# A change to a kernel

A Trainium2 kernel in Tile. Each change is traced through the code before it is run; then its result is given, and at the end why.

## The inputs

From the reference program:

~~~python
D_MODEL = 1024
BATCH = 1
SEQ = 256
DEPTH = 2
N_MIXERS = 2
N_A_LAYERS = (DEPTH + 1) // 2
N_B_LAYERS = DEPTH // 2
EPS = 1e-6
D_FF = ((8 * D_MODEL // 3 + 127) // 128) * 128
A_DK = 128
A_DV = 128
A_HEADS = D_MODEL // A_DK
A_CONV = 4
A_CHUNK = 64
B_HD = 64
B_HEADS = D_MODEL // B_HD
B_KV_HEADS = 4
B_WINDOW = 128
B_BLOCK = 128
DEPTH_2 = 1
N_META = 16
CHUNK = 128
META_PAD = (-N_META) % CHUNK
RET_HEADS = 8
RET_DK = 64
RET_DV = 128
RET_QK_W = RET_HEADS * RET_DK
RET_V_W = RET_HEADS * RET_DV
MLA_HEADS = 8
MLA_Q_RANK = 384
MLA_KV_RANK = 256
MLA_NOPE = 64
MLA_ROPE = 32
MLA_DV = 64
MLA_QK = MLA_NOPE + MLA_ROPE
D_FF_2 = ((-(-8 * D_MODEL // 3) + 255) // 256) * 256
ROPE_BASE = 10000.0
RMS_EPS = 1e-6
GN_EPS = 1e-5
SPLIT_SIZES = (RET_QK_W, RET_QK_W, RET_V_W, RET_V_W, MLA_Q_RANK, MLA_KV_RANK, MLA_ROPE, D_MODEL, D_MODEL)
SPLIT_IDX = tuple(int(s) for s in np.cumsum(SPLIT_SIZES)[:-1])
D_IN = int(sum(SPLIT_SIZES))
_drawn_inputs = setup_inputs
def setup_inputs(seed=0):
    out = dict(first_inputs(seed))
    for name, value in second_inputs(seed + 1).items():
        if name != "x":
            out[name + "_2"] = value
    return out
def setup_inputs(seed=0):
    import zlib
    import numpy as np
    out = dict(_drawn_inputs(seed))
    spreads = {}
    factors = {'ffn1_norm': 3.349,
     'ffn2_norm': 4.405,
     'a_out_norm': 4.481,
     'b_sinks': 2.785,
     'norm_mix_w_2': 3.897,
     'ret_gn_w_2': 8.0,
     'mla_q_norm_w_2': 8.0,
     'mla_kv_norm_w_2': 8.0,
     'norm_ffn_w_2': 13.318,
     'b_b_in': 4.777,
     'b_b_out': 4.677}
    for name, (base, spread) in spreads.items():
        noise = np.random.default_rng([zlib.crc32(name.encode()), seed]).standard_normal(out[name].shape)
        drawn = base * np.exp(spread * noise) if base else spread * noise
        out[name] = __import__('jax').numpy.asarray(drawn.astype(out[name].dtype))
    for name, factor in factors.items():
        out[name] = (out[name] * factor).astype(out[name].dtype)
    return out
~~~

## The kernel

This version passes the check below. Parts that the changes do not touch are left out, as marked.

~~~python
from contextlib import ExitStack
import numpy as np
import concourse.bass as bass
import concourse.tile as tile
from concourse import mybir
from concourse._compat import with_exitstack
F32 = mybir.dt.float32
F32R = mybir.dt.float32r
I32 = mybir.dt.int32
AF = mybir.ActivationFunctionType
ALU = mybir.AluOpType
AX = mybir.AxisListType
PSUM = bass.MemoryType.PSUM
P = 128
D = 1024
KD = 8
S = 256
NM = 16
ST = S + NM
FF = 2816
KF = 22
H = 8
# ... lines 23 to 47 left out
def _tables():
# ... lines 49 to 57 left out
    rot = np.zeros((P, P), np.float32)
# ... lines 59 to 76 left out
    put("cosT", np.tile(np.cos(ar).T, (4, 1)).astype(np.float32))
    put("sinT", np.tile(np.sin(ar).T, (4, 1)).astype(np.float32))
    rel = (pos[None, :S] - pos[:, None]).astype(np.float32)
# ... lines 80 to 91 left out
def _tiles(w, cols):
    k = w.shape[0] // P
    return [np.ascontiguousarray(w[:, c].reshape(k, P, -1).transpose(1, 0, 2)).reshape(P, -1) for c in cols]
def _cat(parts):
    return np.ascontiguousarray(np.concatenate(parts, axis=1))
def _layout(inp):
    inp = {k: np.asarray(v) for k, v in inp.items()}
    ar = np.arange
    def blk(o, n, w=P):
        return [ar(o + w * j, o + w * j + w) for j in range(n)]
    out = {}
    out["xt"] = np.ascontiguousarray(inp["x"][0].T.reshape(KD, P, S).transpose(1, 0, 2)).reshape(P, -1)
    out["mt"] = np.ascontiguousarray(inp["meta_tokens_2"].T.reshape(KD, P, NM).transpose(1, 0, 2)).reshape(P, -1)
    for f in (1, 2):
        for l in range(2):
            gu = inp[f"ffn{f}_w_gu"][l]
            cols = [c for m in range(KF) for c in (ar(m * P, m * P + P), ar(FF + m * P, FF + m * P + P))]
            out[f"gu{f}{l}"] = _cat(_tiles(gu, cols))
            out[f"dn{f}{l}"] = _cat(_tiles(inp[f"ffn{f}_w_down"][l], blk(0, KD)))
    g, u = inp["w_ffn_gate_2"][0], inp["w_ffn_up_2"][0]
    out["gu30"] = _cat([t for a, b in zip(_tiles(g, blk(0, KF)), _tiles(u, blk(0, KF))) for t in (a, b)])
    out["dn30"] = _cat(_tiles(inp["w_ffn_down_2"][0], blk(0, KD)))
    w = inp["a_w_in"][0]
    out["aqk"] = _cat(_tiles(w, [c for h in range(H) for c in (ar(h * P, h * P + P), ar(D + h * P, D + h * P + P))]))
    out["av"] = _cat(_tiles(w, blk(2 * D, 8)))
    out["az"] = _cat(_tiles(w, blk(3 * D, 8)))
    out["aba"] = _cat(_tiles(w, [ar(4 * D, 4 * D + 16)]))
    wa = inp["a_w_out"][0]
    out["aout"] = _cat(_tiles(wa[:512], blk(0, KD)) + _tiles(wa[512:], blk(0, KD)))
    perm = np.concatenate([ar(((pr * 2 + hf) * 4 + gg) * 64, ((pr * 2 + hf) * 4 + gg) * 64 + 64)
                           for pr in range(2) for gg in range(4) for hf in range(2)])
    bcols = [c for c in blk(D, 4)] + [perm[j * P : j * P + P] for j in range(8)]
    out["bin"] = _cat(_tiles(inp["b_w_in"][0], bcols))
    wb = inp["b_w_out"][0][perm]
# ... lines 126 to 134 stand in the diff
    out["wuk"] = _cat(_tiles(inp["w_uk_2"][0], blk(0, 4)))
    out["wuv"] = _cat(_tiles(inp["w_uv_2"][0], [ar(512)]))
    out["wro"] = _cat(_tiles(inp["w_ret_out_2"][0], blk(0, KD)))
    out["wmo"] = _cat(_tiles(inp["w_mla_out_2"][0], blk(0, KD)))
    out["wo"] = _cat(_tiles(inp["w_o_2"][0], blk(0, KD)))
# ... lines 140 to 151 left out
    put("b_b_in", np.concatenate([bb[D:], bb[:D][perm]]))
    put("b_b_out", inp["b_b_out"][0])
    put("norm_mix_2", inp["norm_mix_w_2"][0])
    put("ret_gn", inp["ret_gn_w_2"][0])
    put("mla_q_norm", inp["mla_q_norm_w_2"][0])
    put("mla_kv_norm", inp["mla_kv_norm_w_2"][0])
    put("norm_ffn_2", inp["norm_ffn_w_2"][0])
    put("norm_final_2", inp["norm_final_w_2"])
    out["colv"] = cv
    rows = np.concatenate([inp["a_A_log"][0], inp["a_dt_bias"][0], inp["b_sinks"][0],
# ... lines 162 to 166 left out
def kernel_body(ctx: ExitStack, tc: tile.TileContext, dram: dict, out: bass.AP, dump=None):
    nc = tc.nc
    cp = ctx.enter_context(tc.tile_pool(name="cp", bufs=1))
    wp = ctx.enter_context(tc.tile_pool(name="wp", bufs=3))
    sp = ctx.enter_context(tc.tile_pool(name="sp", bufs=2))
    ps = ctx.enter_context(tc.tile_pool(name="ps", bufs=4, space=PSUM))
    pm = ctx.enter_context(tc.tile_pool(name="pm", bufs=4, space=PSUM))
# ... lines 174 to 177 left out
    def sb(pool, shape, tag, dt=F32, bufs=None):
        if bufs is None:
            return pool.tile(shape, dt, tag=tag, name=nm(tag))
        return pool.tile(shape, dt, tag=tag, name=nm(tag), bufs=bufs)
    def bank(pool, shape):
        return pool.tile(shape, F32, tag="bank", name=nm("bank"))
    def f32(ap):
        return ap.bitcast(F32)
    mm = nc.tensor.matmul
    V = nc.vector
    A = nc.scalar
# ... lines 189 to 191 left out
    XT = sb(cp, [P, KD, ST], "xt")
    X = [XT[:, k, :] for k in range(KD)]
# ... lines 194 to 197 left out
    rowv = sb(cp, [P, 48], "rowv")
# ... lines 199 to 205 left out
    def tab(name, rows=P):
        o, w = _TABS[name]
        return tabs[:rows, o : o + w]
    def col(name, j):
        o, _ = _COLS[name]
        return colv[:, o + j : o + j + 1]
# ... lines 212 to 214 left out
    ident = tab("ident")
    PIECE = 1024
    CHUNK = 2048
    class Stream:
        def __init__(self, name, piece=PIECE):
            self.ap = dram[name]
            self.total = self.ap.shape[1]
            self.psz = piece
            self.csz = CHUNK // piece * piece
            self.raw = {}
            self.part = {}
        def piece(self, j):
            if j in self.part:
                return self.part[j]
            c = j * self.psz // self.csz
            if c not in self.raw:
                n = min(self.csz, self.total - c * self.csz)
                raw = sb(wp, [P, CHUNK], "raw")
                nc.sync.dma_start(raw[:, :n], self.ap[:, c * self.csz : c * self.csz + n])
                self.raw[c] = raw
            raw = self.raw[c]
            o = j * self.psz - c * self.csz
            n = min(self.psz, self.total - j * self.psz)
            hi = sb(wp, [P, PIECE], "whi", F32R, bufs=4)
            lo = sb(wp, [P, PIECE], "wlo", F32R, bufs=4)
            A.copy(hi[:, :n], raw[:, o : o + n])
            V.tensor_tensor(lo[:, :n], raw[:, o : o + n], f32(hi[:, :n]), op=ALU.subtract)
            self.part[j] = (hi, lo)
            return hi, lo
        def at(self, off, w):
            j = off // self.psz
            assert (off + w - 1) // self.psz == j
            hi, lo = self.piece(j)
            o = off - j * self.psz
            return hi[:, o : o + w], lo[:, o : o + w]
    def lin(o, st, off, xs, w=P, n=S):
        last = len(xs) - 1
        for k, (xh, xl) in enumerate(xs):
            wh, wl = st.at(off + k * w, w)
            mm(o, wh, xh[:, :n], start=k == 0, stop=False)
            mm(o, wh, xl[:, :n], start=False, stop=False)
            mm(o, wl, xh[:, :n], start=False, stop=k == last)
    def split(src, hi, lo):
        A.copy(hi, src)
        V.tensor_tensor(lo, src, f32(hi), op=ALU.subtract)
    def rsq(v, sz):
        G.tensor_tensor(v, v, mhalf[:, :sz], op=ALU.pow)
    class Norm:
        def __init__(self):
            self.xs = []
            self.ssq = None
        def add(self, k, src, w, n=S):
# ... lines 267 to 272 left out
        def accum(self, acc, src, n):
# ... lines 274 to 279 left out
            G.tensor_tensor(acc[:, :n], q[:, :n], acc[:, :n], op=ALU.add)
            return acc
    def ssq_nat(b, ssq, n):
        for c in range((n + P - 1) // P):
            m = min(P, n - c * P)
            mm(b[:m, c : c + 1], ssq[:, c * P : c * P + m], ones[:, 0:1], start=True, stop=True)
    def rnorm_nat(ssq, denom, n=S):
        nt = (n + P - 1) // P
        b = bank(pm, [P, 512])
        ssq_nat(b, ssq, n)
        v = sb(sp, [P, 4], "rn", bufs=4)
        if n % P:
            V.memset(v, 1.0)
            V.tensor_scalar(v[:, : nt - 1], b[:, : nt - 1], 1.0 / denom, EPS, op0=ALU.mult, op1=ALU.add)
            V.tensor_scalar(v[: n % P, nt - 1 : nt], b[: n % P, nt - 1 : nt], 1.0 / denom, EPS, op0=ALU.mult, op1=ALU.add)
        else:
            V.tensor_scalar(v[:, :nt], b[:, :nt], 1.0 / denom, EPS, op0=ALU.mult, op1=ALU.add)
        rsq(v[:, :nt], nt)
        return v
    def row_bcast(v, n=S, tag="r"):
        b = bank(pm, [P, 512])
        for c in range((n + P - 1) // P):
            m = min(P, n - c * P)
            mm(b[:, c * P : c * P + m], v[:m, c : c + 1].to_broadcast([m, P]), ident[:m, :m], start=True, stop=True)
        r = sb(sp, [P, ST], tag, bufs=2 if tag == "r" else 1)
        V.tensor_copy(r[:, :n], b[:, :n])
# ... lines 306 to 312 stand in the diff
            for m in range(KF):
                pg = bank(ps, [P, S])
                lin(pg, gu, (2 * m) * D, norm.xs)
                pu = bank(ps, [P, S])
                lin(pu, gu, (2 * m + 1) * D, norm.xs)
                if m == 0:
                    r = rnorm(norm)
                g = sb(sp, [P, S], "ffg")
                V.tensor_tensor(g, pg, r[:, :S], op=ALU.mult)
                u = sb(sp, [P, S], "ffu")
                V.tensor_tensor(u, pu, r[:, :S], op=ALU.mult)
                A.activation(g, g, AF.Silu)
                V.tensor_tensor(u, g, u, op=ALU.mult)
                ah = sb(fp, [P, S], f"ah{m}", F32R)
                al = sb(fp, [P, S], f"al{m}", F32R)
                split(u, ah, al)
                acts.append((ah, al))
            dn = Stream("dn" + name)
# ... lines 331 to 336 stand in the diff
        for d in range(KD):
            pd = bank(ps, [P, S])
            lin(pd, st, off + d * len(xs) * P, xs)
            add(d, pd)
            if after:
                after(d)
    def add_x(d, pd):
        V.tensor_tensor(X[d][:, :S], pd, X[d][:, :S], op=ALU.add)
    def deltanet(norm, after):
        with tc.tile_pool(name="gdn", bufs=1) as gp, tc.tile_pool(name="gdr", bufs=1, space=bass.MemoryType.DRAM) as dp:
            z = Stream("az")
            b = bank(pm, [P, 512])
            lin(b[:16, :S], Stream("aba"), 0, norm.xs, w=16)
            bz = bank(ps, [P, S])
            lin(bz, z, 0, norm.xs)
            r = rnorm(norm)
            baT = sb(gp, [16, S], "baT")
            V.tensor_tensor(baT, b[:16, :S], r[:16, :S], op=ALU.mult)
            b = bank(pm, [P, 512])
            for c in range(2):
                nc.tensor.transpose(b[:, c * 16 : c * 16 + 16], baT[:, c * P : c * P + P], ident[:16, :16])
# ... lines 358 to 360 left out
            V.tensor_tensor(xa, ba[:, :, 8:16], rowv[:, 8:16].unsqueeze(1).to_broadcast([P, 2, 8]), op=ALU.add)
# ... lines 362 to 480 left out
            def invert16(q):
# ... lines 482 to 491 left out
                for j in range(15):
                    n, w = 15 - j, j + 1
                    pr = sb(gp, [64, 64], "prd")[:, : n * w].rearrange("p (a b) -> p a b", b=w)
# ... lines 495 to 526 left out
            def chunks(ps_):
# ... lines 528 to 575 left out
                ob = {}
# ... lines 577 to 601 left out
            aout = Stream("aout")
            def out_half(q, after=None):
                OH = sb(gp, [P, 4, S], f"dn{q}", F32R)
                OL = sb(gp, [P, 4, S], f"dt{q}", F32R)
                xs = []
                for j in range(4):
# ... lines 608 to 610 left out
                    split(zs, OH[:, j, :], OL[:, j, :])
                    xs.append((OH[:, j, :], OL[:, j, :]))
                proj_out(aout, q * 4 * D, xs, add_x, after)
# ... lines 614 to 620 left out
            values(2)
            values(3)
            chunks([2, 3])
            out_half(0)
            out_half(1, after)
# ... lines 626 to 803 stand in the diff
                    c = CK if j < 2 else CQ
                    c.xs.append((ch, cl))
# ... lines 806 to 812 stand in the diff
                    m = P if c < 2 else NM
                    nc.tensor.transpose(b[:m, c, :], kr[:, c * P : c * P + m], ident[:32, :32])
                krn = sb(rp, [P, 3, 32], "krn")
                G.memset(krn, 0.0)
                V.tensor_copy(krn[:, 0:2, :], b[:, 0:2, :])
# ... lines 818 to 824 stand in the diff
                V.tensor_tensor(t1, krn[:, :, 0:16], cosn, op=ALU.mult)
                V.tensor_tensor(t2, krn[:, :, 16:32], sinn, op=ALU.mult)
                for o in (32, 64):
                    V.tensor_tensor(kr4[:, :, o : o + 16], t1, t2, op=ALU.subtract)
                t1 = sb(rp, [P, 3, 16], "t1")
# ... lines 830 to 832 left out
                for o in (48, 80):
                    V.tensor_tensor(kr4[:, :, o : o + 16], t1, t2, op=ALU.add)
                b = bank(pm, [P, ST])
                for c in range(3):
                    m = P if c < 2 else NM
                    nc.tensor.transpose(b[:, c * P : c * P + m], kr4[:m, c, :], ident[:m, :m])
                KFL = [sb(rp, [P, ST], f"kf{h}") for h in range(H)]
                for h in range(H):
                    o = slice(64, 128) if h % 2 == 0 else slice(0, 64)
                    A.copy(KFL[h][o, :], b[o, :])
                rkn = rnorm_nat(CK.ssq, 256, ST)
                rkb = row_bcast(rkn, ST, tag="rkv")
                stk, stv = Stream("wuk"), Stream("wuv")
                for j in range(4):
                    b = bank(ps, [P, ST])
                    lin(b, stk, j * 2 * P, CK.xs, n=ST)
                    for hf in range(2):
                        o = slice(hf * 64, hf * 64 + 64)
                        V.tensor_tensor(KFL[2 * j + hf][o, :], b[o, :], rkb[o, :], op=ALU.mult)
                VN = sb(rp, [P, 3, 512], "vnat")
                for c in range(3):
                    m = P if c < 2 else NM
                    b = bank(ps, [P, 512])
                    for k in range(2):
                        wh, wl = stv.at(k * 512, 512)
                        xh, xl = CK.xs[k]
                        xh, xl = xh[:, c * P : c * P + m], xl[:, c * P : c * P + m]
                        mm(b[:m, :], xh, wh, start=k == 0, stop=False)
                        mm(b[:m, :], xl, wh, start=False, stop=False)
                        mm(b[:m, :], xh, wl, start=False, stop=k == 1)
                    A.activation(VN[:m, c, :], b[:m, :], AF.Copy, scale=rkn[:m, c : c + 1])
                rqn = rnorm_nat(CQ.ssq, 384)
# ... lines 865 to 871 stand in the diff
                        for k in range(3):
                            o = hf * 1152 + k * 384
                            xh, xl = CQ.xs[k]
                            xh, xl = xh[:, i * P : i * P + P], xl[:, i * P : i * P + P]
                            wh, wl = stq.at(o, 384)
                            mm(bf, xh, wh, start=k == 0, stop=False)
# ... lines 878 to 884 stand in the diff
                    x1, x2 = qraw[:, :, 64:80], qraw[:, :, 80:96]
                    q4 = qn.rearrange("p (a b) d -> p a b d", b=2)
                    r4 = qraw.rearrange("p (a b) d -> p a b d", b=2)
                    V.tensor_copy(q4[:, :, 0, 0:64], r4[:, :, 0, 0:64])
                    V.tensor_copy(q4[:, :, 1, 64:128], r4[:, :, 1, 0:64])
# ... lines 890 to 895 left out
                    V.tensor_tensor(q4[:, :, 0, 64:80], ta[:, :, 0, :], tb[:, :, 0, :], op=ALU.subtract)
                    V.tensor_tensor(q4[:, :, 1, 32:48], ta[:, :, 1, :], tb[:, :, 1, :], op=ALU.subtract)
# ... lines 898 to 903 left out
                    V.tensor_tensor(q4[:, :, 0, 80:96], ta[:, :, 0, :], tb[:, :, 0, :], op=ALU.add)
                    V.tensor_tensor(q4[:, :, 1, 48:64], ta[:, :, 1, :], tb[:, :, 1, :], op=ALU.add)
                    for h in range(0, H, 4):
                        b = bank(pm, [P, 4, P])
                        for j in range(4):
                            nc.tensor.transpose(b[:, j, :], qn[:, h + j, :], ident)
                        A.copy(QF[:, h : h + 4, i * P : i * P + P], b)
# ... lines 911 to 952 stand in the diff
                    ga = []
                    for j in range(2):
                        b = bank(ps, [P, S])
                        lin(b, st, (2 * d + j) * D, xs)
                        t = sb(rp, [P, S], f"ga{j}", bufs=2)
                        V.tensor_tensor(t, b, r[:, :S], op=ALU.mult)
                        A.activation(t, t, AF.Sigmoid)
                        ga.append(t)
                    b = bank(ps, [P, S])
                    lin(b, stm, d * 4 * P, MO)
# ... lines 963 to 972 stand in the diff
        cur[0] = Norm()
        new = cur[0]
        def after(d):
            new.add(d, X[d], col(name, d))
        return after
    for d in range(KD):
        cur[0].add(d, X[d], col("ffn1_norm0", d))
    n = cur[0]
    ffn("10", n, feed("mix_norm0"), 0.5)
    if dump:
        dump("x1", X[0][:, :S])
    n = cur[0]
    deltanet(n, feed("ffn2_norm0"))
    if dump:
        dump("x2", X[0][:, :S])
    n = cur[0]
    ffn("20", n, feed("ffn1_norm1"), 0.5)
    n = cur[0]
    ffn("11", n, feed("mix_norm1"), 0.5)
    n = cur[0]
    window(n, feed("ffn2_norm1"))
    if dump:
        dump("x3", X[0][:, :S])
    wfm = sb(cp, [P, KD], "wfm")
    V.tensor_tensor(wfm, cols("final_norm"), cols("norm_mix_2"), op=ALU.mult)
    mixn = Norm()
    ssf = [None]
    def after_last(d):
        xh = sb(cp, [P, ST], f"xh{d}", F32R)
        xl = sb(cp, [P, ST], f"xl{d}", F32R)
        for sl, w in ((slice(0, S), wfm[:, d : d + 1]), (slice(S, ST), col("norm_mix_2", d))):
            A.activation(xh[:, sl], X[d][:, sl], AF.Copy, scale=w)
            V.scalar_tensor_tensor(xl[:, sl], X[d][:, sl], w, f32(xh[:, sl]), op0=ALU.mult, op1=ALU.subtract)
        mixn.xs.append((xh, xl))
        ssf[0] = mixn.accum(ssf[0], X[d], S)
# ... lines 1008 to 1014 stand in the diff
    v = sb(sp, [P, 4], "rn", bufs=4)
    rf2 = sb(sp, [P, 4], "rn", bufs=4)
    V.memset(v, 1.0)
    V.tensor_tensor(rf2[:, :2], rf[:, :2], rf[:, :2], op=ALU.mult)
    V.tensor_tensor(v[:, :2], b[:, :2], rf2[:, :2], op=ALU.mult)
    V.tensor_copy(v[:NM, 2:3], b[:NM, 2:3])
    V.tensor_scalar(v[:, :3], v[:, :3], 1.0 / D, EPS, op0=ALU.mult, op1=ALU.add)
    rsq(v[:, :3], 3)
    V.tensor_tensor(v[:, :2], v[:, :2], rf[:, :2], op=ALU.mult)
    r = row_bcast(v, ST)
    rfb = row_bcast(rf, S, tag="rfb")
    for d in range(KD):
# ... lines 1027 to 1033 stand in the diff
    fin = Norm()
    def after_fin(d):
        fin.ssq = fin.accum(fin.ssq, X[d], S)
    ffn("30", n, after_fin, 1.0)
    r = rnorm(fin)
    for d in range(KD):
        o = sb(sp, [P, S], "ffg")
        V.scalar_tensor_tensor(o, X[d][:, :S], col("norm_final_2", d), r[:, :S], op0=ALU.mult, op1=ALU.mult)
        nc.sync.dma_start(out[d * P : d * P + P, :], o)
def kernel(**inputs):
# ... lines 1044 to 1048 left out
    out = nc.dram_tensor("out", (D, S), F32, kind="ExternalOutput").ap()
# ... lines 1050 to 1053 left out
~~~

## The check

Each version is built for the chip and then run in the instruction-level simulator with its race detector on. The run must end, and the outputs must be finite and agree with the reference within bounds. A version can fail by a data race, a semaphore race, a deadlock, NaN or inf, wrong values, a read of memory that it has not written, or a refusal by the build. The simulator fills memory that was never written with NaN and refuses most reads of bytes that still belong to an earlier tile. Tile gives a tile its slot at its first write; tiles of one tag take their slots in the order in which the code first writes them, while other ready work may be reordered; a deadlock over slots is found when the kernel is built.

## Change 1, to the kernel above

~~~diff
--- before.py
+++ after.py
@@ -126,9 +126,7 @@
     out["bout"] = _cat(_tiles(wb[:512], blk(0, KD)) + _tiles(wb[512:], blk(0, KD)))
     w = inp["w_in_2"][0]
     o_rq, o_rk, o_rv, o_rg, o_cq, o_ckv, o_kr, o_gr, o_gm = 0, 512, 1024, 2048, 3072, 3456, 3712, 3744, 4768
-    out["wrg"] = _cat(_tiles(w, blk(o_rg, 8)))
-    out["wrk"] = _cat(_tiles(w, blk(o_rk, 4) + blk(o_rq, 4)))
-    out["wrv"] = _cat(_tiles(w, blk(o_rv, 8)))
+    out["wret"] = _cat(_tiles(w, [c for p in range(4) for c in blk(o_rk + p * P, 1) + blk(o_rq + p * P, 1) + blk(o_rv + 2 * p * P, 2) + blk(o_rg + 2 * p * P, 2)]))
     out["wkv"] = _cat(_tiles(w, blk(o_ckv, 2) + blk(o_cq, 3) + [ar(o_kr, o_kr + 32)]))
     out["wga"] = _cat(_tiles(w, [c for j in range(8) for c in (ar(o_gr + j * P, o_gr + j * P + P), ar(o_gm + j * P, o_gm + j * P + P))]))
     out["wuq"] = _cat(_tiles(inp["w_uq_2"][0], blk(0, 2, 384)))
@@ -306,7 +304,7 @@
         return r
     def rnorm(norm):
         return row_bcast(rnorm_nat(norm.ssq, D))
-    def ffn(name, norm, after, scale):
+    def ffn(name, norm, after, scale, hook=None):
         with tc.tile_pool(name=nm("ffn"), bufs=1) as fp:
             gu = Stream("gu" + name)
             acts = []
@@ -331,6 +329,8 @@
             for d in range(KD):
                 pd = bank(ps, [P, S])
                 lin(pd, dn, d * FF, acts)
+                if hook:
+                    hook(d)
                 V.scalar_tensor_tensor(X[d][:, :S], pd, scale, X[d][:, :S], op0=ALU.mult, op1=ALU.add)
                 after(d)
     def proj_out(st, off, xs, add, after=None):
@@ -626,178 +626,201 @@
     def window(norm, after):
         with tc.tile_pool(name="swa", bufs=1) as gp:
             st = Stream("bin")
-            QKV = []
-            b0 = [bank(ps, [P, S]) for j in range(2)]
-            for j in range(12):
-                b = b0[j] if j < 2 else bank(ps, [P, S])
-                if j == 0:
-                    lin(b0[0], st, 0, norm.xs)
-                    lin(b0[1], st, D, norm.xs)
-                    r = rnorm(norm)
-                elif j > 1:
+            QKV = {}
+            first = [bank(ps, [P, S]) for j in range(2)]
+            for j in range(2):
+                lin(first[j], st, j * D, norm.xs)
+            r = rnorm(norm)
+            def proj(j):
+                if j < 2:
+                    b = first[j]
+                else:
+                    b = bank(ps, [P, S])
                     lin(b, st, j * D, norm.xs)
                 t = sb(gp, [P, S], f"qkv{j}")
                 V.tensor_tensor(t, b, r[:, :S], op=ALU.mult)
                 V.tensor_scalar(t, t, col("b_b_in", j), None, op0=ALU.add)
-                QKV.append(t)
-                if j == 3:
-                    vn = sb(gp, [P, 2, S], "vn")
-                    b = bank(pm, [P, 2, S])
-                    for c in range(2):
-                        for q in range(2):
-                            nc.tensor.transpose(b[:, c, q * P : q * P + P], QKV[2 + q][:, c * P : c * P + P], ident)
-                    V.tensor_copy(vn, b)
-            KT, QT = QKV[0:2], QKV[4:12]
+                QKV[j] = t
             sc = 64 ** -0.5
+            sk8 = sb(gp, [P, 16], "sk8")
+            V.tensor_scalar(sk8, rowv[:, 16:32], 1.0 / sc, None, op0=ALU.mult)
+            PE = {}
+            def scores(pr, blk, hf):
+                n, w = 2 * pr + hf, (blk + 1) * P
+                rows = slice(hf * 64, hf * 64 + 64)
+                pe = sb(gp, [P, 4, w], f"pe{blk}{hf}", bufs=2)
+                gb = 2 if blk else 4
+                for g in range(0, 4, gb):
+                    b = bank(pm, [P, gb, w])
+                    for i in range(gb):
+                        mm(b[:, i, :], QKV[4 + pr * 4 + g + i][rows, blk * P : blk * P + P], QKV[pr][rows, :w], start=True, stop=True)
+                    msk = tab("swa") if blk else tab("swa0")
+                    V.tensor_tensor(pe[:, g : g + gb, :], b, msk.unsqueeze(1).to_broadcast([P, gb, w]), op=ALU.add)
+                mx = sb(gp, [P, 4], "mx", bufs=4)
+                V.tensor_reduce(mx, pe, axis=AX.X, op=ALU.max)
+                V.tensor_tensor(mx, mx, sk8[:, 4 * n : 4 * n + 4], op=ALU.max)
+                nmx = sb(gp, [P, 4], "nmx", bufs=4)
+                V.tensor_scalar(nmx, mx, -sc, None, op0=ALU.mult)
+                es = sb(gp, [P, 4], "es", bufs=4)
+                V.tensor_tensor(es, rowv[:, 16 + 4 * n : 20 + 4 * n], nmx, op=ALU.add)
+                A.activation(es, es, AF.Exp)
+                l = sb(gp, [P, 4], "l", bufs=4)
+                for g in range(4):
+                    A.activation(pe[:, g, :], pe[:, g, :], AF.Exp, bias=nmx[:, g : g + 1], scale=sc, accum_out=l[:, g : g + 1])
+                V.tensor_tensor(l, l, es, op=ALU.add)
+                V.reciprocal(l, l)
+                for g in range(4):
+                    V.tensor_scalar(pe[:, g, :], pe[:, g, :], l[:, g : g + 1], None, op0=ALU.mult)
+                PE[pr, blk, hf] = pe
             OH = [sb(gp, [P, 4, S], f"oh{q}", F32R) for q in range(2)]
             OL = [sb(gp, [P, 4, S], f"ol{q}", F32R) for q in range(2)]
-            sk8 = sb(gp, [P, 16], "sk8")
-            V.tensor_scalar(sk8, rowv[:, 16:32], 1.0 / sc, None, op0=ALU.mult)
+            def mix(pr, blk):
+                ob = bank(pm, [P, 4, P])
+                for hf in range(2):
+                    n = 2 * pr + hf
+                    for c in range(blk + 1):
+                        b = bank(ps, [P, 4, P])
+                        for g in range(4):
+                            nc.tensor.transpose(b[:, g, :], PE[pr, blk, hf][:, g, c * P : c * P + P], ident)
+                        pt = sb(gp, [P, 4, P], "pt", bufs=4)
+                        A.copy(pt, b)
+                        mm(ob[hf * 64 : hf * 64 + 64, :, :], vn[:, c, n * 64 : n * 64 + 64], pt, start=c == 0, stop=c == blk)
+                split(ob, OH[pr][:, :, blk * P : blk * P + P], OL[pr][:, :, blk * P : blk * P + P])
+            stw = Stream("bout")
+            def add_b(d, pd):
+                V.scalar_tensor_tensor(X[d][:, :S], pd, col("b_b_out", d), X[d][:, :S], op0=ALU.add, op1=ALU.add)
+            for j in range(4):
+                proj(j)
+            vn = sb(gp, [P, 2, S], "vn")
+            b = bank(pm, [P, 2, S])
+            for c in range(2):
+                for q in range(2):
+                    nc.tensor.transpose(b[:, c, q * P : q * P + P], QKV[2 + q][:, c * P : c * P + P], ident)
+            V.tensor_copy(vn, b)
             for pr in range(2):
+                for j in range(4):
+                    proj(4 + 4 * pr + j)
                 for blk in range(2):
-                    nk = blk + 1
-                    ob = bank(pm, [P, 4, P])
                     for hf in range(2):
-                        n = 2 * pr + hf
-                        rows = slice(hf * 64, hf * 64 + 64)
-                        pe = sb(gp, [P, 4, S], "pe", bufs=2)
-                        mx = sb(gp, [P, 4], "mx", bufs=2)
-                        for g in range(4):
-                            b = bank(pm, [P, S])
-                            w = nk * P
-                            mm(b[:, :w], QT[pr * 4 + g][rows, blk * P : blk * P + P], KT[pr][rows, :w], start=True, stop=True)
-                            V.tensor_tensor(pe[:, g, :w], b[:, :w], tab("swa") if blk else tab("swa0"), op=ALU.add)
-                        V.tensor_reduce(mx, pe[:, :, : nk * P], axis=AX.X, op=ALU.max)
-                        V.tensor_tensor(mx, mx, sk8[:, 4 * n : 4 * n + 4], op=ALU.max)
-                        nmx = sb(gp, [P, 4], "nmx", bufs=2)
-                        V.tensor_scalar(nmx, mx, -sc, None, op0=ALU.mult)
-                        es = sb(gp, [P, 4], "es", bufs=2)
-                        V.tensor_tensor(es, rowv[:, 16 + 4 * n : 20 + 4 * n], nmx, op=ALU.add)
-                        A.activation(es, es, AF.Exp)
-                        l = sb(gp, [P, 4], "l", bufs=2)
-                        for g in range(4):
-                            A.activation(pe[:, g, : nk * P], pe[:, g, : nk * P], AF.Exp, bias=nmx[:, g : g + 1], scale=sc, accum_out=l[:, g : g + 1])
-                        V.tensor_tensor(l, l, es, op=ALU.add)
-                        rl = sb(gp, [P, 4], "rl", bufs=2)
-                        V.reciprocal(rl, l)
-                        for g in range(4):
-                            V.tensor_scalar(pe[:, g, : nk * P], pe[:, g, : nk * P], rl[:, g : g + 1], None, op0=ALU.mult)
-                        for c in range(nk):
-                            b = bank(pm, [P, 4, P])
-                            for g in range(4):
-                                nc.tensor.transpose(b[:, g, :], pe[:, g, c * P : c * P + P], ident)
-                            pt = sb(gp, [P, 4, P], "pt", bufs=3)
-                            A.copy(pt, b)
-                            mm(ob[rows, :, :], vn[:, c, n * 64 : n * 64 + 64], pt, start=c == 0, stop=c == nk - 1)
-                    oh, ol = OH[pr][:, :, blk * P : blk * P + P], OL[pr][:, :, blk * P : blk * P + P]
-                    A.copy(oh, ob)
-                    V.tensor_tensor(ol, ob, f32(oh), op=ALU.subtract)
-            st = Stream("bout")
+                        scores(pr, blk, hf)
+                for blk in range(2):
+                    mix(pr, blk)
             for pr in range(2):
                 xs = [(OH[pr][:, t, :], OL[pr][:, t, :]) for t in range(4)]
-                if pr == 0:
-                    proj_out(st, 0, xs, lambda d, pd: V.scalar_tensor_tensor(X[d][:, :S], pd, col("b_b_out", d), X[d][:, :S], op0=ALU.add, op1=ALU.add))
-                else:
-                    proj_out(st, 4 * D, xs, add_x, after)
-    def retention_mla(norm, r, after):
+                proj_out(stw, pr * 4 * D, xs, add_x if pr else add_b, after if pr else None)
+    class Decay:
+        def __init__(self, pool):
+            self.pool = pool
+            self.nlg = sb(pool, [P, 16], "nlg")
+            A.activation(self.nlg, rowv[:, 32:48], AF.Exp)
+            self.lg = sb(pool, [P, 16], "lg")
+            V.tensor_scalar(self.lg, self.nlg, -1.0, None, op0=ALU.mult)
+            self.t = {}
+        def head(self, h):
+            rel = sb(self.pool, [P, 3 * S], f"dec{h}")
+            V.tensor_scalar(rel, tab("rel"), self.nlg[:, 8 + h : 9 + h], None, op0=ALU.mult)
+            V.scalar_tensor_tensor(rel, tab("rel"), self.lg[:, h : h + 1], rel, op0=ALU.mult, op1=ALU.min)
+            A.activation(rel, rel, AF.Exp)
+            self.t[h] = rel.rearrange("p (c i) -> p c i", c=3)
+    def retention_mla(norm, r, dec, after):
         xs = norm.xs
+        Y = [None] * H
         with tc.tile_pool(name="mx", bufs=1) as gp:
-            YR = [sb(gp, [P, S], f"yr{d}") for d in range(KD)]
-            YH = [sb(gp, [P, S], f"yh{d}", F32R) for d in range(KD)]
-            YL = [sb(gp, [P, S], f"yl{d}", F32R) for d in range(KD)]
             with tc.tile_pool(name="ret", bufs=1) as rp:
-                st = Stream("wrg")
-                RG = []
-                for j in range(H):
-                    b = bank(ps, [P, S])
-                    lin(b, st, j * D, xs)
-                    t = sb(rp, [P, S], f"rg{j}")
-                    V.tensor_tensor(t, b, r[:, :S], op=ALU.mult)
-                    A.activation(t, t, AF.Silu)
-                    RG.append(t)
-                nlg = sb(rp, [P, 16], "nlg")
-                A.activation(nlg, rowv[:, 32:48], AF.Exp)
-                lg = sb(rp, [P, 16], "lg")
-                V.tensor_scalar(lg, nlg, -1.0, None, op0=ALU.mult)
-                st = Stream("wrk")
-                RK, RQ = [], []
-                for j in range(8):
-                    n = ST if j < 4 else S
+                st = Stream("wret")
+                def proj(i, n):
                     b = bank(ps, [P, n])
-                    lin(b, st, j * D, xs, n=n)
-                    t = sb(rp, [P, n], "rkraw", bufs=2)
-                    V.tensor_tensor(t, b, r[:, :n], op=ALU.mult)
-                    b = bank(pm, [P, n])
-                    mm(b, tab("rot"), t, start=True, stop=True)
-                    o = sb(rp, [P, n], f"rk{j}")
-                    V.tensor_tensor(o, b, tab("sinT")[:, :n], op=ALU.mult)
-                    V.tensor_tensor(t, t, tab("cosT")[:, :n], op=ALU.mult)
-                    V.tensor_tensor(o, o, t, op=ALU.add)
-                    (RK if j < 4 else RQ).append(o)
-                st = Stream("wrv")
-                RV = []
-                for h in range(H):
-                    b = bank(ps, [P, ST])
-                    lin(b, st, h * D, xs, n=ST)
-                    t = sb(rp, [P, ST], "rvraw", bufs=2)
-                    V.tensor_tensor(t, b, r[:, :ST], op=ALU.mult)
-                    b = bank(pm, [P, 3, P])
-                    for c in range(3):
-                        m = P if c < 2 else NM
-                        nc.tensor.transpose(b[:m, c, :], t[:, c * P : c * P + m], ident)
-                    o = sb(rp, [P, 3, P], f"rv{h}")
-                    A.copy(o[:, 0:2, :], b[:, 0:2, :])
-                    A.copy(o[:NM, 2, :], b[:NM, 2, :])
-                    RV.append(o)
-                for h in range(H):
-                    rows = slice((h % 2) * 64, (h % 2) * 64 + 64)
-                    rel = sb(rp, [P, 3 * S], "rel", bufs=2)
-                    V.tensor_scalar(rel, tab("rel"), nlg[:, 8 + h : 9 + h], None, op0=ALU.mult)
-                    V.scalar_tensor_tensor(rel, tab("rel"), lg[:, h : h + 1], rel, op0=ALU.mult, op1=ALU.min)
-                    A.activation(rel, rel, AF.Exp)
-                    pt = sb(rp, [P, 3, S], "ptr", bufs=2)
-                    b = bank(pm, [P, 2, S])
-                    for c in range(2):
-                        mm(b[:, c, :], RK[h // 2][rows, c * P : c * P + P], RQ[h // 2][rows, :], start=True, stop=True)
-                    bm = bank(pm, [NM, S])
-                    mm(bm, RK[h // 2][rows, S:ST], RQ[h // 2][rows, :], start=True, stop=True)
-                    rel3 = rel.rearrange("p (c i) -> p c i", c=3)
-                    V.scalar_tensor_tensor(pt[:, 0:2, :], b, 64 ** -0.5, rel3[:, 0:2, :], op0=ALU.mult, op1=ALU.mult)
-                    V.scalar_tensor_tensor(pt[:NM, 2, :], bm, 64 ** -0.5, rel3[:NM, 2, :], op0=ALU.mult, op1=ALU.mult)
-                    b = bank(pm, [P, 2, P])
-                    st6 = sb(rp, [P, 2, 6], "st6", bufs=2)
-                    mv = sb(rp, [P, 2, 2], "mv", bufs=2)
-                    for i in range(2):
+                    lin(b, st, i * D, xs, n=n)
+                    return b
+                def ret_in(p):
+                    out = []
+                    for i, n in ((0, ST), (1, S)):
+                        b = proj(6 * p + i, n)
+                        t = sb(rp, [P, n], "rkraw", bufs=2)
+                        V.tensor_tensor(t, b, r[:, :n], op=ALU.mult)
+                        b = bank(pm, [P, n])
+                        mm(b, tab("rot"), t, start=True, stop=True)
+                        o = sb(rp, [P, n], f"rk{i}", bufs=2)
+                        V.tensor_tensor(o, b, tab("sinT")[:, :n], op=ALU.mult)
+                        V.tensor_tensor(t, t, tab("cosT")[:, :n], op=ALU.mult)
+                        V.tensor_tensor(o, o, t, op=ALU.add)
+                        out.append(o)
+                    rv, rg = [], []
+                    for hh in range(2):
+                        b = proj(6 * p + 2 + hh, ST)
+                        t = sb(rp, [P, ST], "rvraw", bufs=2)
+                        V.tensor_tensor(t, b, r[:, :ST], op=ALU.mult)
+                        b = bank(pm, [P, 3, P])
                         for c in range(3):
                             m = P if c < 2 else NM
-                            mm(b[:, i, :], pt[:m, c, i * P : i * P + P], RV[h][:m, c, :], start=c == 0, stop=c == 2)
-                    for i in range(2):
-                        V.bn_stats(st6[:, i, :], b[:, i, :])
-                        V.bn_aggr(mv[:, i, :], st6[:, i, :])
-                    rs = sb(rp, [P, 2], "rs", bufs=2)
+                            nc.tensor.transpose(b[:m, c, :], t[:, c * P : c * P + m], ident)
+                        o = sb(rp, [P, 3, P], f"rv{hh}", bufs=2)
+                        A.copy(o[:, 0:2, :], b[:, 0:2, :])
+                        A.copy(o[:NM, 2, :], b[:NM, 2, :])
+                        rv.append(o)
+                    for hh in range(2):
+                        b = proj(6 * p + 4 + hh, S)
+                        t = sb(rp, [P, S], f"rg{hh}", bufs=2)
+                        V.tensor_tensor(t, b, r[:, :S], op=ALU.mult)
+                        A.activation(t, t, AF.Silu)
+                        rg.append(t)
+                    return out[0], out[1], rv, rg
+                def ret(p, rk, rq, rv, rg):
+                    bm = bank(pm, [NM, 2, S])
+                    pts = []
+                    for hh in range(2):
+                        rows = slice(hh * 64, hh * 64 + 64)
+                        b = bank(pm, [P, 2, S])
+                        for c in range(2):
+                            mm(b[:, c, :], rk[rows, c * P : c * P + P], rq[rows, :], start=True, stop=True)
+                        mm(bm[:, hh, :], rk[rows, S:ST], rq[rows, :], start=True, stop=True)
+                        pt = sb(rp, [P, 3, S], f"ptr{hh}", bufs=2)
+                        d3 = dec.t[2 * p + hh]
+                        V.scalar_tensor_tensor(pt[:, 0:2, :], b, 64 ** -0.5, d3[:, 0:2, :], op0=ALU.mult, op1=ALU.mult)
+                        pts.append(pt)
+                    for hh in range(2):
+                        d3 = dec.t[2 * p + hh]
+                        V.scalar_tensor_tensor(pts[hh][:NM, 2, :], bm[:, hh, :], 64 ** -0.5, d3[:NM, 2, :], op0=ALU.mult, op1=ALU.mult)
+                    b = bank(pm, [P, 4, P])
+                    for hh in range(2):
+                        for i in range(2):
+                            for c in range(3):
+                                m = P if c < 2 else NM
+                                mm(b[:, 2 * hh + i, :], pts[hh][:m, c, i * P : i * P + P], rv[hh][:m, c, :], start=c == 0, stop=c == 2)
+                    st6 = sb(rp, [P, 4, 6], "st6", bufs=2)
+                    mv = sb(rp, [P, 4, 2], "mv", bufs=2)
+                    for u in range(4):
+                        V.bn_stats(st6[:, u, :], b[:, u, :])
+                        V.bn_aggr(mv[:, u, :], st6[:, u, :])
+                    rs = sb(rp, [P, 4], "rs", bufs=2)
                     V.tensor_scalar(rs, mv[:, :, 1], GN_EPS, None, op0=ALU.add)
-                    rsq(rs, 2)
-                    yn = sb(rp, [P, 2, P], "yn", bufs=2)
-                    for i in range(2):
-                        V.tensor_scalar(yn[:, i, :], b[:, i, :], mv[:, i, 0:1], rs[:, i : i + 1], op0=ALU.subtract, op1=ALU.mult)
-                    b = bank(pm, [P, 2, P])
-                    for i in range(2):
-                        nc.tensor.transpose(b[:, i, :], yn[:, i, :], ident)
-                    V.scalar_tensor_tensor(RG[h], b.rearrange("p a b -> p (a b)"), col("ret_gn", h), RG[h], op0=ALU.mult, op1=ALU.mult)
-                    split(RG[h], YH[h], YL[h])
+                    rsq(rs, 4)
+                    yn = sb(rp, [P, 4, P], "yn", bufs=2)
+                    for u in range(4):
+                        V.tensor_scalar(yn[:, u, :], b[:, u, :], mv[:, u, 0:1], rs[:, u : u + 1], op0=ALU.subtract, op1=ALU.mult)
+                    b = bank(pm, [P, 4, P])
+                    for u in range(4):
+                        nc.tensor.transpose(b[:, u, :], yn[:, u, :], ident)
+                    for hh in range(2):
+                        h = 2 * p + hh
+                        V.scalar_tensor_tensor(rg[hh], b[:, 2 * hh : 2 * hh + 2, :].rearrange("p a b -> p (a b)"), col("ret_gn", h), rg[hh], op0=ALU.mult, op1=ALU.mult)
+                        y = sb(dec.pool, [P, 3, S], f"dec{h}", F32R)
+                        split(rg[hh], y[:, 0, :], y[:, 1, :])
+                        Y[h] = y
+                for p in range(4):
+                    ret(p, *ret_in(p))
             with tc.tile_pool(name="mla", bufs=1) as rp:
                 str_ = Stream("wro")
                 st = Stream("wkv")
                 CK, CQ = Norm(), Norm()
-                CKR, CQR = [], []
                 for j in range(5):
                     n = ST if j < 2 else S
                     b = bank(ps, [P, n])
                     lin(b, st, j * D, xs, n=n)
-                    t = sb(rp, [P, ST], "craw", bufs=2)
+                    t = sb(gp, [P, ST], "craw", bufs=2)
                     V.tensor_tensor(t[:, :n], b, r[:, :n], op=ALU.mult)
-                    ch = sb(rp, [P, n], f"ch{j}", F32R)
-                    cl = sb(rp, [P, n], f"cl{j}", F32R)
+                    ch = sb(gp, [P, n], f"ch{j}", F32R)
+                    cl = sb(gp, [P, n], f"cl{j}", F32R)
                     w = col("mla_kv_norm", j) if j < 2 else col("mla_q_norm", j - 2)
                     A.activation(ch, t[:, :n], AF.Copy, scale=w)
                     V.scalar_tensor_tensor(cl, t[:, :n], w, f32(ch), op0=ALU.mult, op1=ALU.subtract)
@@ -806,7 +829,7 @@
                     c.ssq = c.accum(c.ssq, t, n)
                 b = bank(ps, [32, ST])
                 lin(b, st, 5 * D, xs, w=32, n=ST)
-                kr = sb(rp, [P, ST], "craw", bufs=2)[:32, :]
+                kr = sb(gp, [P, ST], "craw", bufs=2)[:32, :]
                 V.tensor_tensor(kr, b, r[:32, :ST], op=ALU.mult)
                 b = bank(pm, [P, 3, 32])
                 for c in range(3):
@@ -818,7 +841,7 @@
                 V.tensor_copy(krn[:NM, 2, :], b[:NM, 2, :])
                 cosn = tab("cosn").rearrange("p (c d) -> p c d", c=3)
                 sinn = tab("sinn").rearrange("p (c d) -> p c d", c=3)
-                kr4 = sb(rp, [P, 3, P], "kr4")
+                kr4 = sb(rp, [P, 3, P], "pe", bufs=2)
                 G.memset(kr4, 0.0)
                 t1 = sb(rp, [P, 3, 16], "t1")
                 t2 = sb(rp, [P, 3, 16], "t2")
@@ -865,7 +888,7 @@
                 stq = Stream("wuq", 768)
                 QF = sb(rp, [P, H, S], "qf")
                 for i in range(2):
-                    qraw = sb(rp, [P, 8, 96], "qraw")
+                    qraw = sb(rp, [P, 8, 96], "pe", bufs=2)
                     for hf in range(2):
                         b = bank(ps, [P, 4, 96])
                         bf = b.rearrange("p a b -> p (a b)")
@@ -878,7 +901,7 @@
                             mm(bf, xl, wh, start=False, stop=False)
                             mm(bf, xh, wl, start=False, stop=k == 2)
                         A.activation(qraw[:, 4 * hf : 4 * hf + 4, :], b, AF.Copy, scale=rqn[:, i : i + 1])
-                    qn = sb(rp, [P, 8, P], "qn")
+                    qn = sb(rp, [P, 8, P], "pt", bufs=2)
                     G.memset(qn, 0.0)
                     cb = cosn[:, i, :].unsqueeze(1).to_broadcast([P, 8, 16])
                     sbb = sinn[:, i, :].unsqueeze(1).to_broadcast([P, 8, 16])
@@ -911,42 +934,53 @@
                 sc = 96 ** -0.5
                 MO = []
                 for pr in range(4):
+                    pe = sb(rp, [P, 4, ST], "pe", bufs=2)
+                    mx = sb(rp, [P, 4], "mx", bufs=2)
+                    l = sb(rp, [P, 4], "l", bufs=2)
+                    bs = []
+                    for u in range(4):
+                        h, i = 2 * pr + u // 2, u % 2
+                        b = bank(pm, [P, ST])
+                        mm(b, QF[:, h, i * P : i * P + P], KFL[h], start=True, stop=True)
+                        V.tensor_reduce(mx[:, u : u + 1], b, axis=AX.X, op=ALU.max)
+                        bs.append(b)
+                    V.tensor_scalar(mx, mx, -sc, None, op0=ALU.mult)
+                    for u in range(4):
+                        A.activation(pe[:, u, :], bs[u], AF.Exp, bias=mx[:, u : u + 1], scale=sc, accum_out=l[:, u : u + 1])
+                    V.reciprocal(l, l)
+                    for u in range(4):
+                        V.tensor_scalar(pe[:, u, :], pe[:, u, :], l[:, u : u + 1], None, op0=ALU.mult)
+                    pt = sb(rp, [P, 2, 2, S], "pt", bufs=2)
+                    ptm = sb(rp, [NM, 2, S], "ptm", bufs=1)
+                    bm = bank(ps, [NM, 2, S])
+                    for hf in range(2):
+                        b = bank(ps, [P, 2, S])
+                        for c in range(3):
+                            m = P if c < 2 else NM
+                            for i in range(2):
+                                o = b[:, c, i * P : i * P + P] if c < 2 else bm[:, hf, i * P : i * P + P]
+                                nc.tensor.transpose(o, pe[:, 2 * hf + i, c * P : c * P + m], ident)
+                        A.copy(pt[:, hf, :, :], b)
+                    V.tensor_copy(ptm, bm)
                     ob = bank(pm, [P, S])
                     for hf in range(2):
                         h = 2 * pr + hf
-                        pe = sb(rp, [P, 2, ST], "pe", bufs=2)
-                        mx = sb(rp, [P, 2], "mx", bufs=2)
-                        l = sb(rp, [P, 2], "l", bufs=2)
-                        for i in range(2):
-                            b = bank(pm, [P, ST])
-                            mm(b, QF[:, h, i * P : i * P + P], KFL[h], start=True, stop=True)
-                            V.tensor_reduce(mx[:, i : i + 1], b, axis=AX.X, op=ALU.max)
-                            V.tensor_scalar(mx[:, i : i + 1], mx[:, i : i + 1], -sc, None, op0=ALU.mult)
-                            A.activation(pe[:, i, :], b, AF.Exp, bias=mx[:, i : i + 1], scale=sc, accum_out=l[:, i : i + 1])
-                        V.reciprocal(l, l)
-                        for i in range(2):
-                            V.tensor_scalar(pe[:, i, :], pe[:, i, :], l[:, i : i + 1], None, op0=ALU.mult)
-                        b = bank(pm, [P, 2, S])
-                        bm = bank(pm, [NM, S])
-                        for c in range(3):
-                            m = P if c < 2 else NM
-                            for i in range(2):
-                                o = b[:, c, i * P : i * P + P] if c < 2 else bm[:, i * P : i * P + P]
-                                nc.tensor.transpose(o, pe[:, i, c * P : c * P + m], ident)
-                        pt = sb(rp, [P, 3, S], "pt", bufs=2)
-                        A.copy(pt[:, 0:2, :], b)
-                        V.tensor_copy(pt[:NM, 2, :], bm)
-                        for c in range(3):
-                            m = P if c < 2 else NM
-                            mm(ob[hf * 64 : hf * 64 + 64, :], VN[:m, c, h * 64 : h * 64 + 64], pt[:m, c, :], start=c == 0, stop=c == 2)
+                        o = ob[hf * 64 : hf * 64 + 64, :]
+                        for c in range(2):
+                            mm(o, VN[:, c, h * 64 : h * 64 + 64], pt[:, hf, c, :], start=c == 0, stop=False)
+                        mm(o, VN[:NM, 2, h * 64 : h * 64 + 64], ptm[:, hf, :], start=False, stop=True)
                     oh = sb(rp, [P, S], f"oh{pr}", F32R)
                     ol = sb(rp, [P, S], f"ol{pr}", F32R)
                     split(ob, oh, ol)
                     MO.append((oh, ol))
+                YR = []
+                ys = [(y[:, 0, :], y[:, 1, :]) for y in Y]
                 for d in range(KD):
                     b = bank(ps, [P, S])
-                    lin(b, str_, d * D, list(zip(YH, YL)))
-                    A.copy(YR[d], b)
+                    lin(b, str_, d * D, ys)
+                    t = sb(gp, [P, S], f"yr{d}")
+                    A.copy(t, b)
+                    YR.append(t)
                 st, stm = Stream("wga"), Stream("wmo")
                 ME = []
                 for d in range(KD):
@@ -963,10 +997,9 @@
                     V.tensor_tensor(ga[1], b, ga[1], op=ALU.mult)
                     V.tensor_tensor(ga[0], YR[d], ga[0], op=ALU.mult)
                     V.tensor_tensor(ga[0], ga[0], ga[1], op=ALU.add)
-                    mh = sb(gp, [P, S], f"yh{d}", F32R)
-                    ml = sb(gp, [P, S], f"yl{d}", F32R)
-                    split(ga[0], mh, ml)
-                    ME.append((mh, ml))
+                    m = sb(dec.pool, [P, 3, S], f"dec{d}", F32R)
+                    split(ga[0], m[:, 0, :], m[:, 1, :])
+                    ME.append((m[:, 0, :], m[:, 1, :]))
             proj_out(Stream("wo"), 0, ME, add_x, after)
     cur = [Norm()]
     def feed(name):
@@ -1008,7 +1041,13 @@
         V.tensor_scalar(X[d][:, :S], X[d][:, :S], col("final_norm", d), None, op0=ALU.mult)
         mixn.ssq = mixn.accum(mixn.ssq, X[d], ST)
     n = cur[0]
-    ffn("21", n, after_last, 0.5)
+    dpool = ctx.enter_context(tc.tile_pool(name="dec", bufs=1))
+    dec = []
+    def decays(d):
+        if d == 0:
+            dec.append(Decay(dpool))
+        dec[0].head(d)
+    ffn("21", n, after_last, 0.5, decays)
     rf = rnorm_nat(ssf[0], D)
     b = bank(pm, [P, 512])
     ssq_nat(b, mixn.ssq, ST)
@@ -1027,7 +1066,7 @@
         V.tensor_tensor(X[d][:, :S], X[d][:, :S], rfb[:, :S], op=ALU.mult)
     if dump:
         dump("x4", X[0][:, :S])
-    retention_mla(mixn, r, feed("norm_ffn_2"))
+    retention_mla(mixn, r, dec[0], feed("norm_ffn_2"))
     if dump:
         dump("x5", X[0][:, :S])
     n = cur[0]
~~~

### Trace

1. Hunks in order.
- `_layout`: `wrg`, `wrk`, `wrv` merge into `wret`, six tiles per pair p.
- `ffn`: gains `hook(d)` in the down projection.
- `window`: split into `proj`, `scores`, `mix`; tags `pe{blk}{hf}` with bufs=2; score banks hold `gb` heads; transposes move to `ps`.
- `Decay`: `nlg`, `lg`, `dec{h}` in new pool `dec` (bufs=1).
- Retention: per pair; `bm` becomes `[NM, 2, S]`; y reuses tag `dec{h}`.
- MLA inputs: `craw`, `ch`, `cl` move to `gp`; `kr4`, `qraw` take tag `pe`; `qn` takes `pt`.
- MLA attention: four `pm` banks at once; new `ptm`; `bm` in `ps`.
- `YR` after MLA; `ME` in tag `dec{d}`.
- Driver: `dpool`, `decays`.

2. Layout. Per p the order is rk, rq, rv(2p), rv(2p+1), rg(2p), rg(2p+1), each 8·128 = 1024 columns. `proj(6*p+i)` reads offset (6·p+i)·D. For p=3 the indices are 18 to 23, of 24 tiles. Heads 2p and 2p+1 are rows 0:64 and 64:128 of block p, matching `rows`.

3. `window` start. `first[0]` and `first[1]` hold two `ps` slots until `proj(0)` and `proj(1)`. `rnorm` uses `pm` only. `vn` is assigned before the first `mix` call, so the closure resolves.

4. `scores` shapes. blk=0: gb=4, w=128, 4·128·4 = 2048 bytes. blk=1: gb=2, w=256, 2048 bytes. Each fits one bank. The old code added `tab("swa0")` to `b[:, :128]` and `tab("swa")` to `b[:, :256]`, so the widths agree with `to_broadcast([P, gb, w])`. Can two row tiles share a score bank? `rows` is fixed by `hf` for the whole call, so every matmul into one `b` starts at the same partition. Each has `start=True, stop=True`; clearing bits leaves the data readable.

5. `mix`. `ob` keeps one `pm` slot. hf=0 writes partitions 0:64 and hf=1 writes 64:128, different quadrants, so `start=c == 0` of hf=1 does not clear the first group. The transposes go to separate `ps` tiles. Each `pe` tag gets two tiles (pr=0, pr=1) with bufs=2, so no slot wait arises. The `bout` pieces: pr=0 uses offsets d·512 (pieces 0 to 3), pr=1 starts at 4096, in rising order.

6. `Decay`. `decays(0)` builds `nlg` and `lg` from `rowv`, then `head(d)` runs for d = 0 to 7. Every `dec.t[h]` is fully written before `ret` reads it. The tiles are `[P, 768]` fp32, 3072 bytes; eight take 24 KiB per partition, live from `ffn("21")` onward. `ffn` holds 44 KiB of activations beside it. The full SBUF total cannot be formed, since `tabs` and `colv` are left out. The removed `YH`/`YL` free 16 KiB in `gp`, and retention no longer holds all heads together.

7. Tag `dec{h}`, one slot, three tenants. y of head h is first written by `split(rg[hh], y[:, 0, :], y[:, 1, :])`; the readers of `rel` are the two `scalar_tensor_tensor` lines earlier in the same `ret`. `m` in `dec{d}` needs Y[d] released; its last reader is `lin(b, str_, d * D, ys)` at d=7, written before the `ME` loop and independent of it. Plane 2 of y and m is never written and never read. No cycle forms here.

8. `ret`, the score matmuls. The lines, with `bm = bank(pm, [NM, 2, S])` allocated once outside the `hh` loop:
- hh=0: two matmuls into `b` with operands at partitions 0:64, then `mm(bm[:, 0, :], rk[0:64, 256:272], rq[0:64, :])`.
- hh=1: two matmuls into a new `b` with operands at partitions 64:128, then `mm(bm[:, 1, :], rk[64:128, 256:272], rq[64:128, :])`.
`bm` is 2·256·4 = 2048 bytes on partitions 0:16: one bank, quadrant 0. The Trainium skill, "TensorE: Matmul & The Clock Gate", states that the row tile follows the operands' start partition and that matmuls in distinct row groups run concurrently. The two `bm` writes are therefore row tile 0 and row tile 64.

9. Does anything order those two writes? The Trainium skill, "PSUM — Partial Sum Buffer", states that different row tiles may not access one bank at the same time, that software must synchronise them, and that such writes of one tiling mode into one bank and quadrant raise the collision error. Tile gives two TensorE instructions queue order only, which does not cover row tiles. The writes touch disjoint columns (0:256 and 256:512), so no data dependency links them. The only readers of `bm` are in the second loop, `for hh in range(2): ... bm[:, hh, :]`, after both writes. Could a slot wait separate them? The hh=1 `b` may wait for a `pm` release, but that release comes from readers of earlier tiles, not from the hh=0 `bm` write. The two matmuls between them carry no wait on its completion. The old line `bm = bank(pm, [NM, S])` sat inside the head loop and gave each row tile its own tile; that separation is removed. This is an unordered PSUM bank conflict, first met at p=0.

10. Rest of `ret`. `pm` holds `bm` and two `b`, three of four slots. The output bank takes four groups in sequence with disjoint columns; each group finishes before the next `start`, and all operands start at partition 0. `rsq(rs, 4)` needs `mhalf` at least 4 wide; its definition is left out, and earlier printed calls go up to 3.

11. MLA tags. `pe`: kr4, qraw(0), qraw(1), then `pe` per pr. kr4 is released by its transposes before qraw(1). `pt`: qn(0), qn(1), then `pt`; each `qn` is released after its transposes. `G.memset` covers `kr4` and `qn` completely before partial writes.

12. MLA attention banks. `bs` holds all four `pm` slots until the Exp, which needs all four maxima. Is another `pm` tile live? The earlier `ob` is released by `split`, which does not depend on the new scores, and the new `ob` is written after the Exp. In `ps`, `bm` and two `b` take three slots. The transposes all read `pe` from partition 0, one row tile. Both halves of `bm` are written before `V.tensor_copy(ptm, bm)`. The `ob` groups sit in different quadrants, with `stop=True` on the `ptm` matmul.

13. Weighing. The fault the printed lines establish is step 9: two row tiles writing `bm` with nothing between them, present in the program on every schedule. A build refusal for space or for the `mhalf` width would come earlier, but neither is shown by the printed lines. The forecast is a data race, a PSUM bank conflict on `bm` in `ret`.

Verdict before the run: it fails with a data race (chance of passing: 27 in 100).

### Result

The version failed with a data race.

~~~text
PsumBankConflict: PSUM bank conflict (core 0): PE WRITE(bank_2100_13042) and the earlier PE WRITE(bank_2100_13042) both use PSUM bank 5, partitions 0-31, and nothing orders them: the earlier instruction is PE instruction #8377 and engine PE is only synchronized with PE instructions through #8323. PSUM collision: two Tensor Engine matmuls from different row tiles (stationary operands at SBUF partitions 0 and 64, tiling mode 64x32) write the same PSUM bank quadrant (partitions 0-15 and 0-15) without ordering. The PE array runs different row tiles of one tiling mode concurrently; on trn2 this is NRT error 1004 (PSUM_COLLISION) at 4 or more fp32 columns per matmul and silently wrong sums at 1-2 columns.
Prior Instruction I-13046 :  PE Matmult out=[dt.float32@bank_2100_13042_set:[[512, 16], [1, 256]]] in=[dt.float32@rk1_2077_12894_set:[[256, 64], [1, 256]], dt.float32@rk0_2071_12857_set+256:[[272, 64], [1, 16]]] start_tensor_calc=True stop_tensor_calc=True tile_size=(64, 32) tile_position=(0, 0) 
Current Instruction I-13052 :  PE Matmult out=[dt.float32@bank_2100_13042_set+256:[[512, 16], [1, 256]]] in=[dt.float32@rk1_2077_12894_set+16384:[[256, 64], [1, 256]], dt.float32@rk0_2071_12857_set+17664:[[272, 64], [1, 16]]] start_tensor_calc=True stop_tensor_calc=True tile_size=(64, 32) tile_position=(64, 0)  update:S[PE_49]++1
~~~

## Trying a fix

Step 9 found it: `bank_2100_13042` is `bm`, bank 5; I-13046 and I-13052 write its columns 0:256 and 256:512 from row tiles 0 and 64, unordered. A repair must give each row tile its own bank, so `bm` moves into the `hh` loop. No other printed bank mixes them.

~~~diff
--- before.py
+++ after.py
@@ -767,5 +767,4 @@
                     return out[0], out[1], rv, rg
                 def ret(p, rk, rq, rv, rg):
-                    bm = bank(pm, [NM, 2, S])
                     pts = []
                     for hh in range(2):
@@ -774,12 +773,11 @@
                         for c in range(2):
                             mm(b[:, c, :], rk[rows, c * P : c * P + P], rq[rows, :], start=True, stop=True)
-                        mm(bm[:, hh, :], rk[rows, S:ST], rq[rows, :], start=True, stop=True)
+                        bm = bank(pm, [NM, S])
+                        mm(bm, rk[rows, S:ST], rq[rows, :], start=True, stop=True)
                         pt = sb(rp, [P, 3, S], f"ptr{hh}", bufs=2)
                         d3 = dec.t[2 * p + hh]
                         V.scalar_tensor_tensor(pt[:, 0:2, :], b, 64 ** -0.5, d3[:, 0:2, :], op0=ALU.mult, op1=ALU.mult)
+                        V.scalar_tensor_tensor(pt[:NM, 2, :], bm, 64 ** -0.5, d3[:NM, 2, :], op0=ALU.mult, op1=ALU.mult)
                         pts.append(pt)
-                    for hh in range(2):
-                        d3 = dec.t[2 * p + hh]
-                        V.scalar_tensor_tensor(pts[hh][:NM, 2, :], bm[:, hh, :], 64 ** -0.5, d3[:NM, 2, :], op0=ALU.mult, op1=ALU.mult)
                     b = bank(pm, [P, 4, P])
                     for hh in range(2):
~~~

Each `bm` now takes its own `pm` slot and is written by one row tile only. `b` and `bm` of both heads fill the four slots; the output bank then waits for the first `b`, whose reader depends on nothing later, so no cycle forms. SBUF use is unchanged, and the failing version was already built. Wrong values or a second fault in the later MLA code remain the main risk. Chance of passing: 88 in 100.

The patched version passed the check.

The run confirms that with one `bm` per `hh` trip the conflict is gone, and that the four `pm` tiles neither deadlock nor put the values out of bounds; the patched version was not run on a chip. The patch cures the fault. It gives up the shared `bm`: `ret` now has four `pm` tiles before its output bank, where there were three. Taking a separate `bm` for each head from `ps` is another possible mend; one shared `bm` in `ps` would keep the fault. The sentence that a repair must give each row tile its own bank is too strict: a wait that orders the second write after the first would also repair it.

## Why change 1 failed

The rule comes from the message and the Trainium skill, "PSUM — Partial Sum Buffer": different row tiles of one tiling mode must not write one bank and quadrant at once, even in disjoint columns, and software must order them. Queue order does not separate such row tiles.

A chip is exposed if the two writes overlap in time: at 256 fp32 columns an overlap gives error 1004 by both sources. Whether they do overlap with two matmuls issued between them was not measured.

The trace in hindsight. Steps 8 and 9 decided it.

Steps 6 (SBUF total) and 10 (`mhalf` width) rested on left-out lines. The build succeeded, and the patched version passed with the same SBUF tiles and `rsq(rs, 4)`, so both doubts close for the check. The trace named no second fault, and the run of the patched version showed none.

To carry over. When a change merges per-head PSUM tiles into one tile, compare the operand start partitions of every matmul that writes it: writes from different row tiles of one tiling mode into the same bank and quadrant need separate tiles, a wait or an explicit drain, even when their columns are disjoint.
